# A change to a kernel

A Trainium2 kernel in Tile. Each change is traced through the code before it is run; then its result is given, and at the end why.

## The inputs

From the reference program:

~~~python
D_MODEL = 4096
BATCH = 1
SEQ = 256
DEPTH = 1
MIX_WIDTH = D_MODEL
NSA_WIDTH = D_MODEL // 2
GM_WIDTH = D_MODEL // 4
MEM_WIDTH = D_MODEL // 4
DH = 128
N_HEADS_NSA = NSA_WIDTH // DH
HEADS_PER_GROUP = 4
N_KV = N_HEADS_NSA // HEADS_PER_GROUP
KV_WIDTH = N_KV * DH
N_BRANCH = 3
CMP_LEN = 32
CMP_STRIDE = 16
SLC_BLOCK = 64
SLC_RATIO = SLC_BLOCK // CMP_STRIDE
TOP_N = 16
WINDOW = 512
Q_BLOCK = 128
CHUNK = 128
GM_GROUPS = 4
GM_DG = GM_WIDTH // GM_GROUPS
MEM_LEN = 256
MEM_HEADS = 4
MEM_DH = MEM_WIDTH // MEM_HEADS
LN_EPS = 1e-5
SPLIT_SIZES = (NSA_WIDTH,
               KV_WIDTH, KV_WIDTH,
               KV_WIDTH, KV_WIDTH,
               KV_WIDTH, KV_WIDTH,
               N_HEADS_NSA * N_BRANCH,
               NSA_WIDTH,
               GM_WIDTH, GM_WIDTH, GM_WIDTH,
               MEM_WIDTH, MEM_WIDTH)
IN_WIDTH = 2 * NSA_WIDTH + 6 * KV_WIDTH + N_HEADS_NSA * N_BRANCH + 3 * GM_WIDTH + 2 * MEM_WIDTH
_first_inputs = setup_inputs
~~~

The reference program's inputs, by name, type and shape:

~~~text
x: float32 [1, 256, 4096]
mem: float32 [1, 256, 4096]
w_in: float32 [4096, 12336]
w_cmp_k1: float32 [4096, 128]
w_cmp_k2: float32 [128, 128]
w_cmp_v1: float32 [4096, 128]
w_cmp_v2: float32 [128, 128]
pe_cmp_k: float32 [32, 128]
pe_cmp_v: float32 [32, 128]
gm_ln_g: float32 [1024]
gm_ln_b: float32 [1024]
w_spatial: float32 [4, 128, 128]
b_spatial: float32 [4, 128]
w_mem_kv: float32 [4096, 2048]
w_out: float32 [4096, 4096]
ln_g: float32 [4096]
ln_b: float32 [4096]
~~~

## The kernel

This version passes the check below.

~~~python
import heapq
from contextlib import ExitStack
import concourse.bass as bass
import concourse.tile as tile
from concourse import mybir
from concourse.masks import make_identity
from concourse._compat import with_exitstack
F32 = mybir.dt.float32
F32R = mybir.dt.float32r
AF = mybir.ActivationFunctionType
OP = mybir.AluOpType
AX = mybir.AxisListType
P = 128
D_MODEL = 4096
SEQ = 256
NT = SEQ // P
KT = D_MODEL // P
DH = 128
HEADS = 16
HG = 4
KV = 4
N_CMP = 15
CMP_STRIDE = 16
CMP_LEN = 32
GM_GROUPS = 4
LN_EPS = 1e-5
ALPHA = 2.0 ** 0.25
SCALE = DH ** -0.5
MSCALE = 256 ** -0.5
FAR = 1e30
GELU_C = 0.7978845608028654
GELU_A = 0.044715
O_Q, O_KC, O_VC, O_KS, O_VS, O_KW, O_VW, O_GATE = 0, 2048, 2560, 3072, 3584, 4096, 4608, 5120
O_ZN, O_U, O_V, O_ZG, O_QM, O_ZM = 5168, 7216, 8240, 9264, 10288, 11312
def slope(h):
    return 2.0 ** (-8.0 * (h + 1) / HEADS)
def bcast_rows(ap, n):
    return bass.AP(tensor=ap.tensor, offset=ap.offset, ap=[[0, P], [1, n]])
@with_exitstack
def decoder_layer(ctx: ExitStack, tc: tile.TileContext, x, mem, w_in, w_cmp_k1, w_cmp_k2, w_cmp_v1,
                  w_cmp_v2, pe_cmp_k, pe_cmp_v, gm_ln_g, gm_ln_b, w_spatial, b_spatial, w_mem_kv,
                  w_out, ln_g, ln_b, out):
    nc = tc.nc
    x2, mem2, out2 = x[0], mem[0], out[0]
    const = ctx.enter_context(tc.tile_pool(name="const", bufs=1))
    pages = ctx.enter_context(tc.tile_pool(name="pages", bufs=18))
    wp = ctx.enter_context(tc.tile_pool(name="wp", bufs=3))
    work = ctx.enter_context(tc.tile_pool(name="work", bufs=2))
    psum = ctx.enter_context(tc.tile_pool(name="psum", bufs=4, space=bass.MemoryType.PSUM))
    ctx.enter_context(tc.manual_schedule())
    def page(dtype, name):
        return pages.tile([P, 2048], dtype, name=name, tag="pg")
    def side_bank(name):
        return psum.tile([P, 512], F32, name=name, tag="sd", bufs=3)
    queue, seq, now = [], [0], [0]
    def later(fn, delay=1, cost=0.0):
        seq[0] += 1
        heapq.heappush(queue, (now[0] + delay, seq[0], cost, fn))
    def chain(items):
        items = [it if len(it) == 3 else (1,) + it for it in items]
        def go(i):
            items[i][2]()
            if i + 1 < len(items):
                later(lambda: go(i + 1), *items[i + 1][:2])
        later(lambda: go(0), *items[0][:2])
    BUDGET = 0.6
    def run_side():
        spent, kept = 0.0, []
        while queue and queue[0][0] <= now[0]:
            ready, s, cost, fn = heapq.heappop(queue)
            if cost and spent and spent + cost > BUDGET:
                kept.append((ready, s, cost, fn))
                continue
            spent += cost
            fn()
        for k in kept:
            heapq.heappush(queue, k)
    zeros = const.tile([P, 32], F32, name="zeros")
    nc.vector.memset(zeros, 0.0)
    def warm_up(n):
        ps = side_bank("ps_warm")
        for _ in range(n):
            nc.tensor.matmul(ps[:32, :P], zeros, zeros[:, 0:1].to_broadcast([P, P]), start=True, stop=True)
    ident = const.tile([P, P], F32, name="ident")
    make_identity(nc, ident)
    eps = const.tile([P, 1], F32, name="eps")
    nc.gpsimd.memset(eps, LN_EPS)
    dist = const.tile([P, SEQ], F32, name="dist")
    nc.gpsimd.iota(dist, pattern=[[-1, SEQ]], base=P, channel_multiplier=1,
                   allow_small_or_imprecise_dtypes=True)
    nc.gpsimd.affine_select(dist, dist, pattern=[[-1, SEQ]], base=P, channel_multiplier=1,
                            compare_op=OP.is_ge, fill=FAR)
    distc = const.tile([P, NT, N_CMP], F32, name="distc")
    nc.gpsimd.iota(distc, pattern=[[P, NT], [-CMP_STRIDE, N_CMP]], base=1 - CMP_LEN,
                   channel_multiplier=1, allow_small_or_imprecise_dtypes=True)
    nc.gpsimd.affine_select(distc, distc, pattern=[[P, NT], [-CMP_STRIDE, N_CMP]], base=1 - CMP_LEN,
                            channel_multiplier=1, compare_op=OP.is_ge, fill=FAR)
    maskc = const.tile([P, NT, N_CMP], F32, name="maskc")
    nc.gpsimd.memset(maskc, 1.0)
    nc.gpsimd.affine_select(maskc, maskc, pattern=[[P, NT], [-CMP_STRIDE, N_CMP]], base=1 - CMP_LEN,
                            channel_multiplier=1, compare_op=OP.is_ge, fill=0.0)
    fst = const.tile([P, NT, 8, 6], F32, name="fst")
    lnc = const.tile([P, NT, 35], F32R, name="lnc")
    mv = const.tile([P, NT, 5], F32, name="mv")
    nc.gpsimd.memset(lnc.bitcast(F32), 0.0)
    nc.gpsimd.memset(lnc[:, :, 2:35:32].bitcast(F32), 1.0)
    gates = const.tile([P, NT, HEADS * 3], F32, name="gates")
    kw3 = const.tile([P, SEQ], F32, name="kw3")
    vcn = const.tile([N_CMP, 2, KV * DH], F32R, name="vcn")
    wsT = const.tile([P, GM_GROUPS, P], F32, name="wsT")
    bT = const.tile([P, GM_GROUPS], F32, name="bT")
    fold = const.tile([P, 2, KV * N_CMP], F32, name="fold")
    idv = ident.rearrange("p (s g c) -> p s g c", s=2, g=KV)
    for a in range(2):
        nc.vector.tensor_tensor(fold[:, a].rearrange("p (g j) -> p g j", g=KV), idv[:, 0, :, a:a + N_CMP],
                                idv[:, 1, :, a:a + N_CMP], op=OP.add)
    peT = const.tile([P, 2, CMP_LEN], F32, name="peT")
    w2 = const.tile([P, 2, DH], F32, name="w2")
    def load_small():
        pe = work.tile([P, 2, 512], F32, name="pe", tag="nat")
        ws = work.tile([P, 2, 512], F32, name="ws", tag="nat")
        wsv = ws[:, 0, :].rearrange("p (g s) -> p g s", g=GM_GROUPS)
        for k, (dst, src) in enumerate((
                (w2[:, 0, :], w_cmp_k2), (w2[:, 1, :], w_cmp_v2), (pe[:CMP_LEN, 0, :DH], pe_cmp_k),
                (pe[:CMP_LEN, 1, :DH], pe_cmp_v), (pe[:GM_GROUPS, 0, DH:2 * DH], b_spatial),
                (wsv, w_spatial.rearrange("g t s -> t g s")))):
            later(lambda dst=dst, src=src: nc.sync.dma_start(dst, src), k + 1)
        later(lambda: nc.gpsimd.affine_select(wsv, wsv, pattern=[[0, GM_GROUPS], [-1, P]], base=0,
                                              channel_multiplier=1, compare_op=OP.is_ge, fill=0.0), 8)
        def t1():
            ps = side_bank("ps_small")
            nc.tensor.transpose(ps[:, 0:CMP_LEN], pe[:CMP_LEN, 0, :DH], ident[:CMP_LEN, :CMP_LEN])
            nc.tensor.transpose(ps[:, 32:32 + CMP_LEN], pe[:CMP_LEN, 1, :DH], ident[:CMP_LEN, :CMP_LEN])
            nc.tensor.transpose(ps[:, 64:64 + GM_GROUPS], pe[:GM_GROUPS, 0, DH:2 * DH],
                                ident[:GM_GROUPS, :GM_GROUPS])
            later(lambda: (nc.vector.tensor_copy(peT.rearrange("p a l -> p (a l)"), ps[:, 0:64]),
                           nc.vector.tensor_copy(bT, ps[:, 64:64 + GM_GROUPS])))
        def t2():
            ps = side_bank("ps_ws")
            for g in range(GM_GROUPS):
                nc.tensor.transpose(ps[:, g * P:(g + 1) * P], wsv[:, g, :], ident)
            later(lambda: nc.scalar.activation(wsT.rearrange("p g t -> p (g t)"), ps, AF.Copy))
        later(t1, 9, 0.3)
        later(t2, 11, 0.5)
    def split_from(src, hi, lo):
        nc.scalar.activation(hi, src, AF.Copy)
        nc.vector.tensor_tensor(lo, src, hi.bitcast(F32), op=OP.subtract)
    def product3(out, w, m, start, stop):
        nc.tensor.matmul(out, w[0], m[1], start=start, stop=False)
        nc.tensor.matmul(out, w[1], m[0], start=False, stop=False)
        nc.tensor.matmul(out, w[0], m[0], start=False, stop=stop)
    def load_rows(src, kg, name):
        t = work.tile([P, NT, 512], F32, name=name, tag="nat")
        nc.sync.dma_start(t, src[:, kg * 512:(kg + 1) * 512].rearrange("(t p) d -> p t d", p=P))
        return t
    def transposed_group(nat, pg, name, staged, halves=(0, 1)):
        pv = pg.rearrange("p (b s t) -> p b s t", b=4, s=2)
        def half(i):
            ps = side_bank(name)
            for b in range(2):
                for t in range(NT):
                    c = (2 * i + b) * P
                    nc.tensor.transpose(ps[:, b * SEQ + t * P:b * SEQ + (t + 1) * P],
                                        nat[:, t, c:c + P], ident)
            pb = ps.rearrange("p (b t) -> p b t", b=2)
            def evac():
                split_from(pb, pv[:, 2 * i:2 * i + 2, 0, :], pv[:, 2 * i:2 * i + 2, 1, :])
            if staged:
                later(evac)
            else:
                evac()
        if staged:
            chain([(0.45, lambda: half(0)), (0.45, lambda: half(1))])
        else:
            for i in halves:
                half(i)
    class Chunk:
        def __init__(self, w, col, width, ops, order, done, name, sums=None, scale=1.0):
            self.w, self.col, self.width, self.ops = w, col, width, ops
            self.order, self.done, self.name = order, done, name
            self.sums, self.scale = sums, scale
            self.acc = []
    chunks = []
    memp = [None] * 8
    xp = [None] * 8
    yp = {}
    def x_op(kt, part, t, src):
        return src[kt // 4][:, ((kt % 4) * 2 + part) * SEQ + t * P:((kt % 4) * 2 + part) * SEQ + (t + 1) * P]
    natural = list(range(KT))
    def add(w, col, width, src, done, name, order=natural):
        chunks.append(Chunk(w, col, width, src, order, done, name))
    def add_T(w, col, src, sums, done, name, scale=1.0):
        chunks.append(Chunk(w, col, 512, src, natural, done, name, sums, scale))
    def sum_block(c, b):
        a, dst = c.acc[b], c.sums(b)
        t = work.tile([P, 512], F32, name="rest", tag="y")[:, :SEQ]
        nc.scalar.activation(t, a[:, SEQ:], AF.Copy, scale=c.scale)
        nc.vector.scalar_tensor_tensor(dst, a[:, :SEQ], c.scale, t, op0=OP.mult, op1=OP.add)
    def buffer_T(name):
        t = [None]
        def sums(b):
            if b == 0:
                t[0] = work.tile([P, 4, SEQ], F32, name=name, tag="nat")
            return t[0][:, b]
        return t, sums
    kmT = [None]
    vm = [None]
    def add_km(j):
        t, sums = buffer_T("km")
        def done(c):
            if j == 0:
                kmT[0] = [page(F32R, "kmT").rearrange("p (b t) -> p b t", b=8) for _ in range(2)]
            for i in range(2):
                b = slice(4 * j + 2 * i, 4 * j + 2 * i + 2)
                split_from(t[0][:, 2 * i:2 * i + 2], kmT[0][0][:, b], kmT[0][1][:, b])
        add_T(w_mem_kv, 512 * j, memp, sums, done, f"km{j}")
    def done_vm(j):
        def f(c):
            if j == 0:
                vm[0] = [page(F32R, "vm").rearrange("p (t n) -> p t n", t=NT) for _ in range(2)]
            for i in range(NT):
                n = slice(j * 512, (j + 1) * 512)
                split_from(c.acc[i], vm[0][0][:, i, n], vm[0][1][:, i, n])
        return f
    def add_z(col, dst, name):
        t, sums = buffer_T("z")
        def done(c):
            d = dst()
            def sig(b):
                nc.scalar.activation(d[:, b], t[0][:, b], AF.Sigmoid)
                later(lambda: nc.vector.tensor_tensor(d[:, b], t[0][:, b], d[:, b], op=OP.mult))
            later(lambda: sig(slice(0, 2)), 5)
            later(lambda: sig(slice(2, 4)), 6)
        add_T(w_in, col, xp, sums, done, name)
    zmT, qmT = [None] * 2, [None] * 2
    def add_zm(j):
        def dst():
            if j == 0:
                zmT[0] = page(F32, "zmT").rearrange("p (j b t) -> p j b t", j=2, b=4)
            return zmT[0][:, j]
        add_z(O_ZM + 512 * j, dst, f"zm{j}")
    def y_page(first, name):
        pg = page(F32R, name)
        yp[first // 4] = pg
        return pg.rearrange("p (b s t) -> p b s t", b=4, s=2)
    def gated(ps, z, dst, lo_dst, name):
        y = work.tile([P, 512], F32, name=name, tag="y")
        nc.vector.tensor_tensor(y.rearrange("p (b t) -> p b t", b=z.shape[1]), ps, z, op=OP.mult)
        yv = y.rearrange("p (b t) -> p b t", b=z.shape[1])
        later(lambda: split_from(yv, dst, lo_dst))
    def add_qm(j):
        t, sums = buffer_T("qm")
        def done(c):
            qmT[j] = page(F32R, "qmT").rearrange("p (b s t) -> p b s t", b=4, s=2)
            for i in range(2):
                b = slice(2 * i, 2 * i + 2)
                split_from(t[0][:, b], qmT[j][:, b, 0], qmT[j][:, b, 1])
            later(lambda: mem_attention(j), 1)
        add_T(w_in, O_QM + 512 * j, xp, sums, done, f"qm{j}", MSCALE)
    def mem_attention(j):
        yv = y_page(24 + 4 * j, f"y_mem{j}")
        prob, pT = {}, {}
        def scores(t):
            ps = side_bank("ps_ms")
            for hh in range(2):
                for b in range(2):
                    blk = 2 * hh + b
                    product3(ps[:, hh * SEQ:(hh + 1) * SEQ],
                             [qmT[j][:, blk, s, t * P:(t + 1) * P] for s in range(2)],
                             [kmT[0][s][:, 4 * j + blk, :] for s in range(2)], b == 0, b == 1)
            def soft():
                nm = work.tile([P, 8], F32, name="nm", tag="st", bufs=6)
                nc.vector.tensor_reduce(nm[:, 0:2], ps.rearrange("p (h m) -> p h m", h=2), axis=AX.X,
                                        op=OP.max, negate=True)
                pr = work.tile([P, 512], F32, name="pm", tag="sm", bufs=5)
                prob[t] = pr
                def exps():
                    for hh in range(2):
                        nc.scalar.activation(pr[:, hh * SEQ:(hh + 1) * SEQ], ps[:, hh * SEQ:(hh + 1) * SEQ], AF.Exp,
                                             bias=nm[:, hh:hh + 1], accum_out=nm[:, 2 + hh:3 + hh])
                def norm():
                    nc.vector.reciprocal(nm[:, 4:6], nm[:, 2:4])
                    for hh in range(2):
                        nc.vector.tensor_scalar_mul(pr[:, hh * SEQ:(hh + 1) * SEQ],
                                                    pr[:, hh * SEQ:(hh + 1) * SEQ], nm[:, 4 + hh:5 + hh])
                later(exps)
                later(norm, 2)
            later(soft)
        def trans(hh):
            ps = side_bank("ps_mt")
            for m in range(2):
                for t in range(NT):
                    nc.tensor.transpose(ps[:, m * SEQ + t * P:m * SEQ + (t + 1) * P],
                                        prob[t][:, hh * SEQ + m * P:hh * SEQ + (m + 1) * P], ident)
            pt = work.tile([P, 2, 512], F32R, name="pTm", tag="pT", bufs=2)
            pT[hh] = pt
            later(lambda: split_from(ps, pt[:, 0], pt[:, 1]))
        def pv(hh):
            ps = side_bank("ps_mo")
            for b in range(2):
                for m in range(2):
                    n = ((2 * j + hh) * 2 + b) * P
                    product3(ps[:, b * SEQ:(b + 1) * SEQ], [vm[0][s][:, m, n:n + P] for s in range(2)],
                             [pT[hh][:, s, m * SEQ:(m + 1) * SEQ] for s in range(2)], m == 0, m == 1)
            later(lambda: gated(ps.rearrange("p (b t) -> p b t", b=2), zmT[0][:, j, 2 * hh:2 * hh + 2, :],
                                yv[:, 2 * hh:2 * hh + 2, 0, :], yv[:, 2 * hh:2 * hh + 2, 1, :], "ym"))
        chain([(1.3, lambda: scores(0)), (1.3, lambda: scores(1)), (4, 0.45, lambda: trans(0)),
               (0.45, lambda: trans(1)), (1.3, lambda: pv(0)), (1.3, lambda: pv(1))])
    def add_cmp(which):
        t, sums = buffer_T("c")
        def done(c):
            blk, u = [], [None, None]
            def half(a, i):
                pe = peT[:, which, a * CMP_STRIDE:(a + 1) * CMP_STRIDE]
                g, n = slice(2 * i, 2 * i + 2), slice(512 * i, 512 * i + 512)
                if i == 0:
                    u[a] = work.tile([P, 4, SEQ], F32, name="cpe", tag="nat") if a == 0 else t[0]
                    blk.append(page(F32R, f"blk{which}").rearrange("p (s n) -> p s n", s=2))
                nc.vector.tensor_tensor(u[a][:, g].rearrange("p g (j l) -> p (g j) l", l=CMP_STRIDE),
                                        t[0][:, g].rearrange("p g (j l) -> p (g j) l", l=CMP_STRIDE),
                                        pe[:, None, :].to_broadcast([P, 32, CMP_STRIDE]), op=OP.add)
                later(lambda: split_from(u[a][:, g].rearrange("p g t -> p (g t)"), blk[a][:, 0, n], blk[a][:, 1, n]))
            for q in range(4):
                later(lambda q=q: half(*divmod(q, 2)), 1 + q)
            later(lambda: compress(which, blk), 3)
        add_T(w_in, (O_KC, O_VC)[which], xp, sums, done, ("kc", "vc")[which])
    def compress(which, blk):
        w1d = (w_cmp_k1, w_cmp_v1)[which]
        acc, w1, w1s, osb = [None], {}, {}, [None]
        def load(i):
            w1[i] = page(F32, "w1").rearrange("p (l h) -> p l h", h=P)
            nc.sync.dma_start(w1[i], w1d[i * 2048:(i + 1) * 2048, :].rearrange("(l p) h -> p l h", p=P))
        def parts(i, j):
            if j == 0:
                w1s[i] = page(F32R, "w1s").rearrange("p (l s h) -> p l s h", s=2, h=P)
            l = slice(4 * j, 4 * j + 4)
            k = slice((8 * i + 4 * j) % 16, (8 * i + 4 * j) % 16 + 4)
            split_from(w1[i // 2][:, k], w1s[i][:, l, 0], w1s[i][:, l, 1])
        def mm(i):
            if i == 0:
                acc[0] = side_bank("ps_h")
            for l in range(8 * i, 8 * i + 8):
                a, r = divmod(l, CMP_STRIDE)
                rows = blk[a].rearrange("p s (c l) -> p (s c) l", l=CMP_STRIDE)[:, :, r]
                nc.tensor.matmul(acc[0][:, a * 256:(a + 1) * 256], rows, w1s[i][:, l % 8].rearrange("p s h -> p (s h)"),
                                 start=(r == 0), stop=(r == CMP_STRIDE - 1))
        def out():
            osb[0] = work.tile([P, 512], F32, name="osb", tag="y")
            nc.scalar.activation(osb[0], acc[0], AF.Copy)
        def add():
            acc[0] = side_bank("ps_h2")
            for q in range(4):
                nc.tensor.matmul(acc[0][:, :n], osb[0][:, q * P:(q + 1) * P], fold[:, q // 2], start=(q == 0),
                                 stop=(q == 3))
        n = KV * N_CMP
        t = work.tile([P, 2, n], F32, name="gelu", tag="gelu", bufs=1)
        def gelu():
            nc.scalar.activation(t[:, 0, :], acc[0][:, :n], AF.Copy)
            nc.vector.tensor_tensor(t[:, 1, :], t[:, 0, :], t[:, 0, :], op=OP.mult)
            nc.vector.tensor_tensor(t[:, 1, :], t[:, 1, :], t[:, 0, :], op=OP.mult)
            nc.vector.scalar_tensor_tensor(t[:, 1, :], t[:, 1, :], GELU_A, t[:, 0, :], op0=OP.mult, op1=OP.add)
            nc.scalar.activation(t[:, 1, :], t[:, 1, :], AF.Tanh, scale=GELU_C)
        def gelu2():
            nc.vector.tensor_scalar(t[:, 1, :], t[:, 1, :], 1.0, 0.5, op0=OP.add, op1=OP.mult)
            nc.vector.tensor_tensor(t[:, 1, :], t[:, 1, :], t[:, 0, :], op=OP.mult)
        def second():
            ps = side_bank("ps_c2")
            if which == 0:
                nc.tensor.matmul(ps[:, :n], w2[:, 0, :], t[:, 1, :], start=True, stop=True)
                later(lambda: nc.vector.tensor_copy(keys_cs()[:, :, 1:16], ps[:, :n].rearrange("p (g j) -> p g j", g=KV)))
            else:
                for g in range(KV):
                    nc.tensor.matmul(ps[:N_CMP, g * DH:(g + 1) * DH], t[:, 1, g * N_CMP:(g + 1) * N_CMP],
                                     w2[:, 1, :], start=True, stop=True)
                later(lambda: split_from(ps[:N_CMP, :], vcn[:, 0], vcn[:, 1]))
        load(0)
        load(1)
        later(lambda: parts(0, 0), 1)
        later(lambda: parts(0, 1), 2)
        items = [(4, 0, lambda: None)]
        for i in range(4):
            if i < 3:
                items.append((0, 0, lambda i=i: parts(i + 1, 0)))
            items.append((0, 0.9, lambda i=i: mm(i)))
            if i < 3:
                items.append((1, 0, lambda i=i: parts(i + 1, 1)))
                items.append((1, 0, lambda: None))
        chain(items + [(0, out), (0.4, add), (0, gelu), (0, lambda: None), (0, gelu2), (0.4, second)])
    vsw, keys = [None], [None]
    KC = 16 + SEQ
    def keys_page():
        if keys[0] is None:
            keys[0] = page(F32, "keys")
        return keys[0]
    def keys_cs():
        return keys_page()[:, :KV * KC].rearrange("p (g k) -> p g k", g=KV)
    def keys_w(g):
        return kw3 if g == 3 else keys_page()[:, KV * KC + g * SEQ:KV * KC + (g + 1) * SEQ]
    def add_k(br):
        def sums(b):
            return keys_w(b) if br else keys_cs()[:, b, 16:KC]
        add_T(w_in, (O_KS, O_KW)[br], xp, sums, lambda c: None, ("ks", "kw")[br])
    def done_v(br, lo, hi, src=0):
        def f(c):
            if vsw[0] is None:
                vsw[0] = [page(F32R, "vsw").rearrange("p (r t n) -> p r t n", r=2, t=NT) for _ in range(2)]
            for i in range(NT):
                split_from(c.acc[i][:, src:src + hi - lo], vsw[0][0][:, br, i, lo:hi], vsw[0][1][:, br, i, lo:hi])
        return f
    def done_vg(c):
        done_v(1, 280, 512)(c)
        for i in range(NT):
            nc.vector.tensor_copy(gates[:, i, :], c.acc[i][:, 232:280])
        later(lambda: nc.scalar.activation(gates, gates, AF.Sigmoid), 2)
    zq = {}
    def add_zn(g):
        def dst():
            zq[g] = page(F32, f"zq{g}").rearrange("p (a h t) -> p a h t", a=2, h=HG)
            return zq[g][:, 0]
        add_z(O_ZN + 512 * g, dst, f"zn{g}")
    def add_q(g):
        add_T(w_in, O_Q + 512 * g, xp, lambda b: zq[g][:, 1, b], lambda c: nsa(g), f"q{g}", SCALE)
    def nsa(g):
        yv = y_page(4 * g, f"y_nsa{g}")
        zT, qT = zq[g][:, 0], zq[g][:, 1]
        a, b = (nsa_block(g, t, yv, zT, qT) for t in range(NT))
        items = a["scores"] + b["scores"][:3] + a["norm"] + a["out"]
        items += b["scores"][3:] + b["norm"] + b["out"]
        chain(items)
    def nsa_block(g, t, yv, zT, qT):
        nk = (t + 1) * P
        d = dist[:, SEQ - nk:]
        hu = 2 - t
        s = work.tile([P, 64], F32, name="coef", tag="coef", bufs=4)
        pc = work.tile([P, HG, 16], F32, name="pc", tag="pc", bufs=4)
        pcv = pc[:, :, :N_CMP]
        probs, pT, o = {}, {}, [None]
        def cmp_soft():
            nc.vector.tensor_reduce(s[:, 48:52], pcv, axis=AX.X, op=OP.max, negate=True)
            nc.vector.tensor_tensor(pcv, pcv, s[:, 48:52, None].to_broadcast([P, HG, N_CMP]), op=OP.add)
            def fin():
                nc.vector.tensor_tensor(pcv, pcv, maskc[:, t, None, :].to_broadcast([P, HG, N_CMP]), op=OP.mult)
                nc.vector.tensor_reduce(s[:, 0:12:3], pcv, axis=AX.X, op=OP.add)
            later(lambda: nc.scalar.activation(pcv, pcv, AF.Exp), 1)
            later(fin, 2)
        def scores(u):
            p = work.tile([P, hu, 2, nk], F32, name="p", tag="sm", bufs=5)
            k0 = N_CMP + nk
            banks = []
            for i in range(hu):
                h = hu * u + i
                probs[h] = p[:, i]
                ps = side_bank("ps_s")
                pw = ps[:, k0:k0 + nk] if t == 0 else side_bank("ps_w")[:, :nk]
                q = qT[:, h, t * P:(t + 1) * P]
                nc.tensor.matmul(ps[:, :k0], q, keys_cs()[:, g, 1:16 + nk], start=True, stop=True)
                nc.tensor.matmul(pw, q, keys_w(g)[:, :nk], start=True, stop=True)
                banks.append((ps, pw))
            def soft():
                for i in range(hu):
                    h = hu * u + i
                    ps, pw = banks[i]
                    nc.vector.scalar_tensor_tensor(pcv[:, h], distc[:, t], -slope(4 * g + h), ps[:, :N_CMP],
                                                   op0=OP.mult, op1=OP.add)
                    if t == 0:
                        nc.vector.scalar_tensor_tensor(p[:, i], d[:, None, :].to_broadcast([P, 2, nk]), -slope(4 * g + h),
                                                       ps[:, N_CMP:k0 + nk].rearrange("p (r k) -> p r k", r=2),
                                                       op0=OP.mult, op1=OP.add)
                    else:
                        for r, sc in enumerate((ps[:, N_CMP:k0], pw)):
                            nc.vector.scalar_tensor_tensor(p[:, i, r], d, -slope(4 * g + h), sc, op0=OP.mult, op1=OP.add)
                nc.vector.tensor_reduce(s[:, 24 + 2 * hu * u:24 + 2 * hu * (u + 1)],
                                        p.rearrange("p h r k -> p (h r) k"), axis=AX.X, op=OP.max, negate=True)
                if u == HG // hu - 1:
                    cmp_soft()
            def exps():
                for i in range(hu):
                    h = hu * u + i
                    for r in range(2):
                        nc.scalar.activation(p[:, i, r], p[:, i, r], AF.Exp,
                                             bias=s[:, 24 + 2 * h + r:25 + 2 * h + r],
                                             accum_out=s[:, 3 * h + 1 + r:3 * h + 2 + r])
            later(soft, 1)
            later(exps, 2)
        def coefs():
            nc.vector.tensor_scalar_max(s[:, 0:12], s[:, 0:12], 1e-30)
            nc.vector.reciprocal(s[:, 12:24], s[:, 0:12])
            nc.vector.tensor_tensor(s[:, 12:24], s[:, 12:24], gates[:, t, 12 * g:12 * g + 12], op=OP.mult)
            nc.vector.tensor_tensor(pcv, pcv, s[:, 12:24:3, None].to_broadcast([P, HG, N_CMP]), op=OP.mult)
        def weigh(h):
            for r in range(2):
                nc.vector.tensor_scalar_mul(probs[h][:, r], probs[h][:, r], s[:, 13 + 3 * h + r:14 + 3 * h + r])
        def trans(r, kb):
            ps = side_bank("ps_pt")
            n = P if r < 2 else N_CMP
            for h in range(HG):
                src = probs[h][:, r, kb * P:(kb + 1) * P] if r < 2 else pcv[:, h]
                nc.tensor.transpose(ps[:n, h * P:(h + 1) * P], src, ident)
            pt = work.tile([P, 2, 512], F32R, name="pT", tag="pT", bufs=2)
            pT[r, kb] = pt[:n]
            later(lambda: split_from(ps[:n], pt[:n, 0], pt[:n, 1]))
        terms = [(2, 0)] + [(r, kb) for kb in range(t + 1) for r in range(2)]
        def pv(i):
            r, kb = terms[i]
            if i == 0:
                o[0] = side_bank("ps_o")
            d = slice(g * DH, (g + 1) * DH)
            w = [vcn[:, s, d] if r == 2 else vsw[0][s][:, r, kb, d] for s in range(2)]
            product3(o[0], w, [pT[r, kb][:, s] for s in range(2)], i == 0, i == len(terms) - 1)
            if i == len(terms) - 1:
                later(lambda: gated(o[0].rearrange("p (b t) -> p b t", b=HG), zT[:, :, t * P:(t + 1) * P],
                                    yv[:, :, 0, t * P:(t + 1) * P], yv[:, :, 1, t * P:(t + 1) * P], "yn"))
        out = [(1, 0.45, lambda: trans(*terms[0])), (0, 0.45, lambda: trans(*terms[1]))]
        for i in range(len(terms)):
            out.append((1, 0.65, lambda i=i: pv(i)))
            if i + 2 < len(terms):
                out.append((0, 0.2, lambda i=i: trans(*terms[i + 2])))
        return {"scores": [(1, 0.9, lambda u=u: scores(u)) for u in range(HG // hu)],
                "norm": [(1 if t == 0 else 4, 0, coefs), (1, 0, lambda: (weigh(0), weigh(1))),
                         (1, 0, lambda: (weigh(2), weigh(3)))],
                "out": out}
    vraw, svb, gmst = [None], [None], [None]
    def done_gv(j):
        def f(c):
            if j == 0:
                vraw[0] = page(F32, "vraw").rearrange("p (t n) -> p t n", t=NT)
                gmst[0] = const.tile([P, NT, 2, 6], F32, name="gmst")
            for i in range(NT):
                nc.scalar.activation(vraw[0][:, i, j * 512:(j + 1) * 512], c.acc[i], AF.Copy)
                nc.vector.bn_stats(gmst[0][:, i, j, :], c.acc[i])
            if j == 1:
                gm_norm()
        return f
    def gm_norm():
        gb = [work.tile([P, 2, 512], F32, name=n, tag="nat") for n in ("gmg", "gmb")]
        gv = [t.rearrange("p a n -> p (a n)") for t in gb]
        nc.sync.dma_start(gv[0], bcast_rows(gm_ln_g, 1024))
        nc.sync.dma_start(gv[1], bcast_rows(gm_ln_b, 1024))
        mv = const.tile([P, NT, 4], F32, name="gmmv")
        def stats():
            for i in range(NT):
                nc.vector.bn_aggr(mv[:, i, 0:2], gmst[0][:, i].rearrange("p a s -> p (a s)"))
                nc.scalar.activation(mv[:, i, 2:3], mv[:, i, 1:2], AF.Sqrt, bias=eps)
        def stats2():
            for i in range(NT):
                nc.vector.reciprocal(mv[:, i, 3:4], mv[:, i, 2:3])
        def norm(i):
            v = vraw[0][:, i, :]
            nc.vector.tensor_scalar(v, v, mv[:, i, 0:1], mv[:, i, 3:4], op0=OP.subtract, op1=OP.mult)
        def affine(i, k, op):
            v = vraw[0][:, i, :]
            nc.vector.tensor_tensor(v, v, gv[k], op=op)
        def spatial(i, gp):
            ps = side_bank("ps_sv")
            for g in range(2):
                n = (2 * gp + g) * 256
                nc.tensor.matmul(ps[:, g * 256:(g + 1) * 256], wsT[:, 2 * gp + g, :], vraw[0][:, i, n:n + 256],
                                 start=True, stop=True)
            def evac():
                if svb[0] is None:
                    svb[0] = page(F32, "svb").rearrange("p (t n) -> p t n", t=NT)
                for g in range(2):
                    n = (2 * gp + g) * 256
                    nc.vector.tensor_scalar_add(svb[0][:, i, n:n + 256], ps[:, g * 256:(g + 1) * 256],
                                                bT[:, 2 * gp + g:2 * gp + g + 1])
            later(evac)
        items = [(0, stats), (0, lambda: None), (0, stats2), (0, lambda: norm(0)), (0, lambda: norm(1))]
        items += [(0, lambda i=i, k=k, op=op: affine(i, k, op)) for i in range(NT)
                  for k, op in ((0, OP.mult), (1, OP.add))]
        items += [(0.9, lambda i=i, gp=gp: spatial(i, gp)) for gp in range(2) for i in range(NT)]
        chain(items)
    def done_zg(j):
        def f(c):
            z = work.tile([P, NT, 512], F32, name="zg", tag="nat")
            for i in range(NT):
                nc.scalar.activation(z[:, i, :], c.acc[i], AF.Sigmoid)
            def times():
                for i in range(NT):
                    nc.vector.tensor_tensor(z[:, i, :], c.acc[i], z[:, i, :], op=OP.mult)
            def gate():
                for i in range(NT):
                    n = svb[0][:, i, j * 512:(j + 1) * 512]
                    nc.vector.tensor_tensor(n, n, z[:, i, :], op=OP.mult)
            later(times, 1)
            later(gate, 2)
        return f
    def done_u(j):
        def f(c):
            nat = work.tile([P, NT, 512], F32, name="yg", tag="nat")
            for i in range(NT):
                nc.vector.tensor_tensor(nat[:, i, :], c.acc[i], svb[0][:, i, j * 512:(j + 1) * 512], op=OP.mult)
            yv = y_page(16 + 4 * j, f"y_gm{j}")
            def evac(i, ps):
                split_from(ps.rearrange("p (b t) -> p b t", b=2), yv[:, 2 * i:2 * i + 2, 0, :],
                           yv[:, 2 * i:2 * i + 2, 1, :])
            def half(i):
                ps = side_bank("ps_yg")
                for b in range(2):
                    for t in range(NT):
                        n = (2 * i + b) * P
                        nc.tensor.transpose(ps[:, b * SEQ + t * P:b * SEQ + (t + 1) * P], nat[:, t, n:n + P], ident)
                later(lambda: evac(i, ps))
            chain([(0.45, lambda: half(0)), (0.45, lambda: half(1))])
        return f
    res, gb = [None] * 4, [None] * 2
    xr, gr = {}, {}
    def res_of(i, n):
        return res[2 * i + n // 4][:, (n % 4) * 512:(n % 4 + 1) * 512]
    def before_out(n):
        xr[n] = load_rows(x2, n, "xr")
        gr[n] = work.tile([P, NT, 512], F32, name="gr", tag="nat")[:, 0, :]
        nc.sync.dma_start(gr[n], bcast_rows(ln_g[n * 512:(n + 1) * 512], 512))
    def load_gb(s):
        t = page(F32, "gbraw")
        gb[s] = page(F32R, "gb")
        nc.gpsimd.memset(t[0:35], 0.0)
        for p0 in (0, 32):
            for r, n, v in ((0, 2, ln_g), (2, 1, ln_b)):
                v = v[s * 2048:(s + 1) * 2048]
                nc.sync.dma_start(t[p0 + r:p0 + r + n], bass.AP(tensor=v.tensor, offset=v.offset,
                                                                ap=[[0, n], [1, 2048]]))
        def parts(q):
            c = slice(q * 512, (q + 1) * 512)
            nc.scalar.activation(gb[s][0:35, c], t[0:35, c], AF.Copy)
            nc.vector.tensor_tensor(gb[s][32:35, c], t[32:35, c], gb[s][32:35, c].bitcast(F32), op=OP.subtract)
        for q in range(4):
            later(lambda q=q: parts(q), 4 + 2 * q)
    def residual(n, i, acc):
        if n % 4 == 0:
            res[2 * i + n // 4] = page(F32, f"res{i}_{n}")
        r = res_of(i, n)
        nc.vector.scalar_tensor_tensor(r, xr[n][:, i, :], ALPHA, acc, op0=OP.mult, op1=OP.add)
        nc.vector.bn_stats(fst[:, i, n, :], r)
    def times_g(n, i):
        r = res_of(i, n)
        nc.vector.tensor_tensor(r, r, gr[n], op=OP.mult)
    def done_out(n):
        def f(c):
            residual(n, 0, c.acc[0])
            later(lambda: residual(n, 1, c.acc[1]), 1)
            later(lambda: times_g(n, 0), 2)
            later(lambda: times_g(n, 1), 3)
        return f
    lnr = [None] * NT
    def ln_coefs(i, meanwhile):
        nc.vector.bn_aggr(mv[:, i, 0:2], fst[:, i].rearrange("p a s -> p (a s)"))
        nc.scalar.activation(mv[:, i, 2:3], mv[:, i, 1:2], AF.Sqrt, bias=eps)
        meanwhile()
        nc.vector.reciprocal(mv[:, i, 3:4], mv[:, i, 2:3])
        nc.vector.scalar_tensor_tensor(mv[:, i, 4:5], mv[:, i, 0:1], -1.0, mv[:, i, 3:4], op0=OP.mult, op1=OP.mult)
        nmr = mv[:, i, 4:5].to_broadcast([P, 2])
        nc.vector.tensor_copy(lnc[:, i, 0:33:32], nmr)
        nc.vector.tensor_tensor(lnc[:, i, 1:34:32], nmr, lnc[:, i, 0:33:32].bitcast(F32), op=OP.subtract)
    def ln_rows(i):
        ps = side_bank("ps_lnc")
        nc.tensor.transpose(ps[:35, :P], lnc[:, i, :].bitcast(F32), ident)
        lnr[i] = work.tile([35, P], F32R, name="lnr", tag="lnr", bufs=2)
        nc.scalar.activation(lnr[i], ps[:35, :P], AF.Copy)
    def ln_piece(i, n):
        ps = side_bank("ps_ln")
        c = slice((n % 4) * 512, (n % 4 + 1) * 512)
        nc.tensor.matmul(ps, lnr[i], gb[n // 4][0:35, c], start=True, stop=True)
        def out():
            r = res_of(i, n)
            nc.vector.scalar_tensor_tensor(r, r, mv[:, i, 3:4], ps, op0=OP.mult, op1=OP.add)
            nc.sync.dma_start(out2[i * P:(i + 1) * P, n * 512:(n + 1) * 512], r)
        return out
    for j in range(2):
        add_km(j)
    for j in range(2):
        add(w_mem_kv, 1024 + 512 * j, 512, memp, done_vm(j), f"vm{j}")
    for j in range(2):
        add_zm(j)
    for j in range(2):
        add_qm(j)
    add_cmp(0)
    add_cmp(1)
    add_k(0)
    add(w_in, O_VS, 512, xp, done_v(0, 0, 512), "vs")
    add_k(1)
    add(w_in, O_VW, 280, xp, done_v(1, 0, 280), "vw")
    add(w_in, O_VW + 280, 280, xp, done_vg, "vg")
    for g in range(KV):
        add_zn(g)
        add_q(g)
    for j in range(2):
        add(w_in, O_V + 512 * j, 512, xp, done_gv(j), f"gv{j}")
    for j in range(2):
        add(w_in, O_ZG + 512 * j, 512, xp, done_zg(j), f"zg{j}")
    for j in range(2):
        add(w_in, O_U + 512 * j, 512, xp, done_u(j), f"u{j}")
    y_order = list(range(24, 32)) + list(range(0, 16)) + list(range(16, 24))
    for n in range(8):
        add(w_out, 512 * n, 512, yp, done_out(n), f"out{n}", y_order)
    KG = 2
    LEAD = 6
    NS = KT // KG
    steps = [(c, k) for c in chunks for k in range(0, KT, KG)]
    nsteps = len(steps)
    tail = nsteps - NS
    raw, parts = {}, {}
    def load(i, pieces=1):
        if i >= nsteps:
            return
        c, k = steps[i]
        t = wp.tile([P, KG, 512], F32, name="w", tag="w", bufs=4)
        r0 = c.order[k] * P
        src = c.w[r0:r0 + KG * P, c.col:c.col + c.width].rearrange("(k p) n -> p k n", p=P)
        for q in range(pieces):
            ks = slice(q * KG // pieces, (q + 1) * KG // pieces)
            nc.sync.dma_start(t[:, ks, :c.width], src[:, ks])
        raw[i] = t
    def split(i, j):
        if i >= nsteps:
            return
        c = steps[i][0]
        kind = "wppywpps"[(i - tail) % 8] if i >= tail else "w"
        if kind == "p":
            if j == 0:
                parts[i] = page(F32R, "wt").rearrange("p (j s n) -> p j s n", j=KG, s=2)
            hi, lo = parts[i][:, j, 0], parts[i][:, j, 1]
        elif kind == "y":
            t = work.tile([P, 2, 512], F32R, name="wt", tag="pT", bufs=2)
            hi, lo = t[:, 0], t[:, 1]
        elif kind == "s":
            hi, lo = (work.tile([P, 512], F32R, name="wt", tag="sm", bufs=5) for _ in range(2))
        else:
            hi = wp.tile([P, 512], F32R, name="wh", tag="wh", bufs=4)
            lo = wp.tile([P, 512], F32R, name="wl", tag="wl", bufs=4)
        split_from(raw[i][:, j, :c.width], hi[:, :c.width], lo[:, :c.width])
        parts[i, j] = hi, lo
    def new_acc(c):
        c.acc.append(psum.tile([P, 512], F32, name="acc", tag="acc", bufs=5))
    def products_T(i, half):
        c, k = steps[i]
        for b in (2 * half, 2 * half + 1):
            if k == 0:
                new_acc(c)
            for j in range(KG):
                kt = c.order[k + j]
                x = c.ops[kt // 4][:, (kt % 4) * 512:(kt % 4 + 1) * 512]
                hi, lo = (w[:, b * P:(b + 1) * P] for w in parts[i, j])
                if k + j < KT - 1:
                    nc.tensor.matmul(c.acc[b], hi, x, start=(k + j == 0), stop=False)
                nc.tensor.matmul(c.acc[b][:, :SEQ], lo, x[:, :SEQ], start=False, stop=False)
                if k + j == KT - 1:
                    nc.tensor.matmul(c.acc[b], hi, x, start=False, stop=True)
            if k == KT - KG:
                if b:
                    sum_block(c, b - 1)
                if b == 3:
                    later(lambda: sum_block(c, 3), 0)
    def products(i, j, tiles=range(NT)):
        c, k = steps[i]
        if c.sums:
            return products_T(i, j)
        hi, lo = parts[i, j]
        kt = c.order[k + j]
        first, last = k + j == 0, k + j == KT - 1
        for t in tiles:
            a = c.acc[t][:, :c.width]
            xh, xl = x_op(kt, 0, t, c.ops), x_op(kt, 1, t, c.ops)
            product3(a, (xh, xl), (hi[:, :c.width], lo[:, :c.width]), first, last)
    mnat = {}
    mnat[0] = work.tile([P, NT, 512], F32, name="mn", tag="nat")
    rows0 = mem2[:, 0:512].rearrange("(t p) d -> p t d", p=P)
    nc.sync.dma_start(mnat[0][:, :, 0:256], rows0[:, :, 0:256])
    load(0, 2)
    nc.sync.dma_start(mnat[0][:, :, 256:512], rows0[:, :, 256:512])
    load(1)
    mnat[1] = load_rows(mem2, 1, "mn")
    load(2)
    warm_up(4)
    memp[0] = page(F32R, "mem0")
    transposed_group(mnat[0], memp[0], "ps_m", False, (0,))
    warm_up(4)
    split(0, 0)
    split(0, 1)
    for i in range(tail):
        now[0] = i
        c, k = steps[i]
        if k == 0 and not c.sums:
            for _ in range(NT):
                new_acc(c)
        load(i + 3)
        if i < 16 and i % 2 == 0 and i // 2 + 2 < 8:
            mnat[i // 2 + 2] = load_rows(mem2, i // 2 + 2, "mn")
        if c.name.startswith("out") and k == 12:
            before_out(int(c.name[3:]))
        if c.name in ("out2", "out3") and k == 8:
            load_gb(int(c.name[3:]) - 2)
        split(i + 1, 0)
        if c.sums:
            split(i + 1, 1)
        products(i, 0)
        if not c.sums:
            split(i + 1, 1)
        products(i, 1)
        if i < 16 and i % 2 == 0 and i // 2 + 1 < 8:
            g = i // 2 + 1
            if g == 1:
                transposed_group(mnat[0], memp[0], "ps_m", False, (1,))
            memp[g] = page(F32R, f"mem{g}")
            transposed_group(mnat[g], memp[g], "ps_m", False)
        if i == 17:
            load_small()
        if c.name == "vm1" and k % 4 == 0:
            g = k // 4
            xp[g] = page(F32R, f"x{g}")
            nat = load_rows(x2, g, "xn")
            later(lambda nat=nat, g=g: transposed_group(nat, xp[g], "ps_x", True), 1)
        if k == KT - KG:
            later(lambda c=c: c.done(c), LEAD + 1 if c.name == "out6" else 1)
        run_side()
    c = chunks[-1]
    for _ in range(NT):
        new_acc(c)
    for k in range(NS + LEAD):
        i = tail + k
        now[0] = i
        load(i + 3)
        if k == LEAD + 5:
            before_out(7)
            nc.scalar.activation(mv[:, 0, 2:3], eps, AF.Sqrt)
        split(i + 1, 0)
        if k == NS + 2:
            ln_rows(0)
        if k < NS:
            products(i, 0, (0,))
        if k >= LEAD:
            products(i - LEAD, 0, (1,))
        split(i + 1, 1)
        if k < NS:
            products(i, 1, (0,))
        if k >= NS + 2:
            ln_piece(0, 2 * (k - NS - 2))()
        if k >= LEAD:
            products(i - LEAD, 1, (1,))
        if k == NS - 1:
            residual(7, 0, c.acc[0])
            ln_coefs(0, lambda: times_g(7, 0))
        if k >= NS + 2 and k < NS + LEAD - 1:
            ln_piece(0, 2 * (k - NS) - 3)()
        run_side()
    assert not queue, len(queue)
    ends = [ln_piece(0, n) for n in range(2 * LEAD - 5, 8)]
    residual(7, 1, c.acc[1])
    ln_coefs(1, lambda: times_g(7, 1))
    for f in ends:
        f()
    ln_rows(1)
    for n in range(8):
        ln_piece(1, n)()
_INS = ["x", "mem", "w_in", "w_cmp_k1", "w_cmp_k2", "w_cmp_v1", "w_cmp_v2", "pe_cmp_k", "pe_cmp_v",
        "gm_ln_g", "gm_ln_b", "w_spatial", "b_spatial", "w_mem_kv", "w_out", "ln_g", "ln_b"]
_OUTS = [((1, SEQ, D_MODEL), "float32")]
def kernel(**inputs):
    import numpy as _np
    import concourse.bacc as _bacc
    import concourse.tile as _tile
    from concourse import mybir as _mybir
    from concourse.bass_utils import run_bass_kernel_spmd as _run
    nc = _bacc.Bacc("TRN2", target_bir_lowering=False, num_devices=1, dynamic_dma_scratch_size=1024)
    arrays, args = {}, []
    for name in _INS:
        a = _np.ascontiguousarray(inputs[name])
        arrays[f"in_{name}_dram"] = a
        args.append(nc.dram_tensor(f"in_{name}_dram", a.shape, _mybir.dt.from_np(a.dtype), kind="ExternalInput").ap())
    for i, (shape, dtype) in enumerate(_OUTS):
        dt = _mybir.dt.from_np(_np.dtype(dtype))
        args.append(nc.dram_tensor(f"out_{i}_dram", shape, dt, kind="ExternalOutput").ap())
    with _tile.TileContext(nc) as tc:
        decoder_layer(tc, *args)
    r = _run(nc, [arrays], core_ids=[0])
    return r.results[0]["out_0_dram"]
~~~

## The check

Each version is built for the chip and then run in the instruction-level simulator with its race detector on. The run must end, and the outputs must be finite and agree with the reference within bounds. A version can fail by a data race, a semaphore race, a deadlock, NaN or inf, wrong values, a read of memory that it has not written, or a refusal by the build. The simulator fills memory that was never written with NaN and refuses most reads of bytes that still belong to an earlier tile. Tile gives a tile its slot at its first write; tiles of one tag take their slots in the order in which the code first writes them, while other ready work may be reordered; a deadlock over slots is found when the kernel is built.

## Change 1, to the kernel above

~~~diff
--- before.py
+++ after.py
@@ -43,7 +43,7 @@
     nc = tc.nc
     x2, mem2, out2 = x[0], mem[0], out[0]
     const = ctx.enter_context(tc.tile_pool(name="const", bufs=1))
-    pages = ctx.enter_context(tc.tile_pool(name="pages", bufs=18))
+    pages = ctx.enter_context(tc.tile_pool(name="pages", bufs=17))
     wp = ctx.enter_context(tc.tile_pool(name="wp", bufs=3))
     work = ctx.enter_context(tc.tile_pool(name="work", bufs=2))
     psum = ctx.enter_context(tc.tile_pool(name="psum", bufs=4, space=bass.MemoryType.PSUM))
~~~

### Trace

1. The diff has one hunk: `tc.tile_pool(name="pages", bufs=18)` becomes `bufs=17`. Every `page(...)` tile has tag "pg" and shape [P, 2048] at 4 bytes, which is 8 KiB per partition. No PSUM bank, semaphore, shape or index is altered.

2. Space: SBUF use falls by 8 KiB per partition, so no allocation can newly overflow. The only question is whether more than 17 pages are ever live at once, and, if so, whether the one kept waiting is released by work that can still run.

3. Memory phase: `mem0`..`mem7` make 8, `kmT` 2 and `vm` 2, giving 12. In `vm1`, `xp[g]` is requested at k = 4g, when mem pages 0..g-1 have had their last products. The count is therefore 12 - g + (g+1) = 13. This fits.

4. Memory attention: x 8, kmT 2, vm 2, zmT 1, qmT 2, y_mem 2 give 17 at most. It fits.

5. Compression of vc: x 8, y_mem 2, keys 1, blk 2, w1 2 and w1s 2 give 17. Could `vsw` (2 more) overlap? `vsw` is written at the end of `vs`, about 33 steps after vc's last step. `compress` starts about 4 steps after vc, and its `mm` items follow at roughly two-step spacing from about step 8. It has ended by then, so 17 suffices.

6. NSA phase, permanent part: x 8 (read until the `u` chunks), y_mem 2 (read by `w_out`), keys 1 and vsw 2 (read by every `nsa`) give 13. With group g, `y_nsa0`..`y_nsa{g-1}` stay until `w_out`.
   - While `zq2` is first written and `nsa(1)` runs: 13 + y_nsa0, y_nsa1 + zq1 + zq2 = 17. It fits.
   - With `nsa(2)` running and `zq3` arriving: 13 + y_nsa0, y_nsa1, y_nsa2 + zq2 + zq3 = 18.

7. Does `zq2` end before `zq3` is first written? Let e be the last step of q2. `done` runs at e+1, and `nsa(2)`'s chain starts at e+2. zn3's last step is e+16, its `done` is e+17, and `later(lambda: sig(slice(0, 2)), 5)` puts the first write of `zq3` at e+22, on ScalarE.
   - Chain of `nsa(2)`: five `scores` at e+2..e+6, block a's `norm` at e+7..e+9, first `trans` at e+10, the second pushed to e+11 by `BUDGET = 0.6`.
   - pv(0) is at e+12, the third trans (0.65 + 0.2 exceeds 0.6) at e+13, pv(1) at e+14, pv(2) at e+15. `gated` and the write of `y_nsa2` follow at about e+16 and e+17.
   - Block b's fourth score is at e+16, its norm at e+20, e+21, e+22, and its transposes and five pv start at e+23.
   So at e+22 `y_nsa2` already owns a slot, and `zq2` is still to be read by block b's `gated(... zT ...)`.

8. Can the wait for a 17th slot be met? The candidates for release are zq2, keys, vsw, x and the y pages. `zq2` needs block b's `gated`, hence its pv, hence `split_from(ps[:n], pt[:n, 0], pt[:n, 1])`, whose first instruction is `nc.scalar.activation(hi, src, AF.Copy)`. That stands behind the blocked Sigmoid in the code's order on ScalarE. x needs the later chunks, whose weight splits also begin on ScalarE. The Trainium skill's PSUM page states that the ScalarE queue is strict FIFO, so an instruction issued behind a waiting one cannot overtake it.

9. Could the scheduler move the Sigmoid behind block b? The kernel enters `tc.manual_schedule()`, whose body is not printed; its name suggests that the written order is kept. If ready work were allowed past, `zq2` would come free and the count could be met. This is the one uncertain point.

10. A second place: in `nsa(3)`, the first write of `y_nsa3` is block a's split on ScalarE. Live then: x 8, y_mem 2, keys 1, vsw 2, y_nsa0..2 3, zq3 1, plus y_nsa3, 18 in all. zq3, keys and vsw are still needed by block b, whose `exps` and splits follow on ScalarE. It has the same shape, so the shortage is not confined to one spot.

11. Afterwards x 8, y 6, vraw and svb are 16, so the later phases add no separate obstacle before the output chunks.

12. Weighing: the page count reaches 18 at `zq3`, first in code order, with its release behind it on the same queue. That forecasts a slot cycle found when the kernel is built, a deadlock. Nothing here changes values or leaves memory unwritten. The remaining chance of passing rests on reordering under `manual_schedule`.

Verdict before the run: it deadlocks (chance of passing: 14 in 100).

### Result

The version deadlocked.

~~~text
DeadlockException: Deadlock detected!
Tile zq3_10580 (needed by I-10732, InstActivation from kernel.py::230) is waiting for a slot of tag 'pg' of pool 'pages' (bufs=17); all of that tag's slots are held by keys_5069, vsw_5826, vsw_5827, x0_1546, x1_1599, x2_1658, x3_1719, x4_1780, x5_1841, x6_1902, x7_1963, y_mem0_3391, y_mem1_3922, y_nsa0_7853, y_nsa1_8932, y_nsa2_10015, zq2_9497.
Tile w_10806 (needed by I-10807, InstDMACopy from kernel.py::711) is waiting for a slot of tag 'w' (without tag= or offset=, a tile's tag is its name) of pool 'wp' (bufs=4); all of that tag's slots are held by w_10676, w_10706, w_10737, w_10771.
If the tiles on a line above must be live at the same time, raise bufs= for their tag or give some of them another tag.
  line 872, in kernel: with _tile.TileContext(nc) as tc:
~~~

## Why change 1 failed

Another version passed the same check. Against the failing version:

~~~diff
--- before.py
+++ after.py
@@ -43,7 +43,7 @@
     nc = tc.nc
     x2, mem2, out2 = x[0], mem[0], out[0]
     const = ctx.enter_context(tc.tile_pool(name="const", bufs=1))
-    pages = ctx.enter_context(tc.tile_pool(name="pages", bufs=17))
+    pages = ctx.enter_context(tc.tile_pool(name="pages", bufs=18))
     wp = ctx.enter_context(tc.tile_pool(name="wp", bufs=3))
     work = ctx.enter_context(tc.tile_pool(name="work", bufs=2))
     psum = ctx.enter_context(tc.tile_pool(name="psum", bufs=4, space=bass.MemoryType.PSUM))
@@ -312,14 +312,15 @@
             blk, u = [], [None, None]
             def half(a, i):
                 pe = peT[:, which, a * CMP_STRIDE:(a + 1) * CMP_STRIDE]
-                g, n = slice(2 * i, 2 * i + 2), slice(512 * i, 512 * i + 512)
+                g = slice(2 * i, 2 * i + 2)
                 if i == 0:
                     u[a] = work.tile([P, 4, SEQ], F32, name="cpe", tag="nat") if a == 0 else t[0]
-                    blk.append(page(F32R, f"blk{which}").rearrange("p (s n) -> p s n", s=2))
+                    blk.append(page(F32R, f"blk{which}").rearrange("p (l s c) -> p l s c", l=CMP_STRIDE, s=2))
                 nc.vector.tensor_tensor(u[a][:, g].rearrange("p g (j l) -> p (g j) l", l=CMP_STRIDE),
                                         t[0][:, g].rearrange("p g (j l) -> p (g j) l", l=CMP_STRIDE),
                                         pe[:, None, :].to_broadcast([P, 32, CMP_STRIDE]), op=OP.add)
-                later(lambda: split_from(u[a][:, g].rearrange("p g t -> p (g t)"), blk[a][:, 0, n], blk[a][:, 1, n]))
+                hi, lo = (blk[a][:, :, s, 32 * i:32 * i + 32].rearrange("p l c -> p c l") for s in range(2))
+                later(lambda: split_from(u[a][:, g].rearrange("p g (j l) -> p (g j) l", l=CMP_STRIDE), hi, lo))
             for q in range(4):
                 later(lambda q=q: half(*divmod(q, 2)), 1 + q)
             later(lambda: compress(which, blk), 3)
@@ -341,7 +342,7 @@
                 acc[0] = side_bank("ps_h")
             for l in range(8 * i, 8 * i + 8):
                 a, r = divmod(l, CMP_STRIDE)
-                rows = blk[a].rearrange("p s (c l) -> p (s c) l", l=CMP_STRIDE)[:, :, r]
+                rows = blk[a][:, r].rearrange("p s c -> p (s c)")
                 nc.tensor.matmul(acc[0][:, a * 256:(a + 1) * 256], rows, w1s[i][:, l % 8].rearrange("p s h -> p (s h)"),
                                  start=(r == 0), stop=(r == CMP_STRIDE - 1))
         def out():
~~~

With `bufs=17`, tag "pg" is one slot short when `zq3` is first written. The message lists the 17 holders: x0 to x7 (8), y_mem0 and y_mem1 (2), keys (1), vsw (2), y_nsa0 to y_nsa2 (3) and zq2 (1). The waiting instruction I-10732 is an InstActivation, the Sigmoid `nc.scalar.activation(d[:, b], t[0][:, b], AF.Sigmoid)` of zn3.

None of the 17 can be released first. The x pages are operands of q3 and the later chunks, the y pages wait for `w_out`, and keys and vsw serve `nsa(3)`. `zq2` is freed only after block b of `nsa(2)` has run `gated(...)`, which reads `zT`. By the trace's count that block's norm ends at that step, and its transposes, products and `gated` are still to be written. They need ScalarE splits (`nc.scalar.activation(hi, src, AF.Copy)`) that the code writes after the Sigmoid. Weight splits stand behind it too, which fits the second line: all four `w` slots are held and the next weight load waits.

The message states that all of the tag's slots are held; that the holders and `zq3` must be live together follows from the code. That later ScalarE work did not pass the Sigmoid is inferred from the stop. Hunk 1, `bufs=18`, supplies the eighteenth slot and cures the shortage.

On a chip. The build stops while the instructions are being ordered, so no program exists and nothing reaches a chip.

The trace in hindsight. The forecast was right. Steps 6 to 8 decided it: 8 + 2 + 1 + 2 + 3 + zq2 + zq3 = 18, with the release of zq2 behind the Sigmoid. The message confirms the first 17 by name.

Step 11 is false in its conclusion. Its 8 + 6 + 2 = 16 holds once `nsa(3)` has ended, but `vraw` is first written when gv0 ends, while block b of `nsa(3)` still needs zq3 and vsw. Then x 8, y_mem 2, vsw 2, y_nsa0 to y_nsa2 3, zq3 and vraw are 17, and y_nsa3 makes 18.

Step 9 was a guess about the unprinted `manual_schedule`; the result settles that no reordering rescued this build. Step 10 is false about keys: by the spacing of step 7, the last score of block b, which is the last reader of keys, is written one step before the first write of `y_nsa3`, so keys can be released. The 18 pages in `nsa(3)` come about with `vraw` in its place; that spot was not reached at 17, and the passing version has the 18 slots.

To carry over. When a pool's `bufs` is lowered, count the tiles of the tag live at each first write, and check whether the release of the next one to be freed needs work written later on the queue that would wait.
